# A change to a kernel

A Trainium2 kernel in raw Bass. Each change is traced through the code before it is run; then its result is given, and at the end why.

## The inputs

From the reference program:

~~~python
D_MODEL = 1024
BATCH = 1
SEQ = 1024
DEPTH = 1
DEC_BATCH = 1
DEC_SEQ = 64
PAST_LEN = 2048
CHUNK = 64
RET_HEADS = 4
RET_DK = 128
RET_DV = 128
RET_WIDTH = RET_HEADS * RET_DV
SB_HEADS = 8
SB_HEAD_DIM = 64
SB_WIDTH = SB_HEADS * SB_HEAD_DIM
MIX_WIDTH = RET_WIDTH + SB_WIDTH
IN_WIDTH = 2 * RET_HEADS * RET_DK + 2 * RET_WIDTH + 3 * SB_WIDTH
SB_BLOCK = 128
ROPE_BASE = 10000.0
N_GROUPS = 4
EXPERTS_PER_GROUP = 4
N_EXPERTS = N_GROUPS * EXPERTS_PER_GROUP
TOP_K_IN_GROUP = 2
D_EXPERT = 512
DEEPNORM_ALPHA = (2.0 * DEPTH) ** 0.25
DEEPNORM_BETA = (8.0 * DEPTH) ** -0.25
LN_EPS = 1e-5
kernel_name = 'hymba_retention_stickbreaking_hmoe_stream_step'
~~~

The reference program's inputs, by name, type and shape:

~~~text
x_prompt: float32 [1, 1024, 1024]
x_sample: float32 [1, 64, 1024]
cache_sb_k: float32 [1, 1, 8, 2048, 64]
cache_sb_v: float32 [1, 1, 8, 2048, 64]
state_ret: float32 [1, 1, 4, 128, 128]
c_prompt: float32 [1, 1024]
c_sample: float32 [1, 1024]
w_in: float32 [1, 1024, 3584]
w_out: float32 [1, 1024, 1024]
ret_norm_g: float32 [1, 512]
sb_norm_g: float32 [1, 512]
w_ada_mix: float32 [1, 1024, 3072]
b_ada_mix: float32 [1, 3072]
ln_mix_g: float32 [1, 1024]
ln_mix_b: float32 [1, 1024]
w_ada_ffn: float32 [1, 1024, 3072]
b_ada_ffn: float32 [1, 3072]
ln_ffn_g: float32 [1, 1024]
ln_ffn_b: float32 [1, 1024]
w_group: float32 [1, 1024, 4]
b_group: float32 [1, 4]
w_router: float32 [1, 1024, 16]
b_router: float32 [1, 16]
w_e_gate: float32 [1, 16, 1024, 512]
w_e_up: float32 [1, 16, 1024, 512]
w_e_down: float32 [1, 16, 512, 1024]
~~~

## The kernel

This version passes the check below. Parts that the changes do not touch are left out, as marked.

~~~python
from contextlib import ExitStack
import numpy as np
import concourse.bass as bass
from concourse import mybir
ALU = mybir.AluOpType
ACT = mybir.ActivationFunctionType
AX = mybir.AxisListType
F32 = mybir.dt.float32
BF16 = mybir.dt.bfloat16
I32 = mybir.dt.int32
P = 128
D = 1024
KC = D // P
SEQ = 1024
DEC = 64
PAST = 2048
TILES = SEQ // P + 1
LAST = TILES - 1
TOK = SEQ + DEC
RET_HEADS = 4
SB_HEADS = 8
PAIRS = SB_HEADS // 2
HD = 64
GROUPS = 4
EPG = 4
EXPERTS = 16
F = 512
FC = F // P
ALPHA = 2.0 ** 0.25
EPS = 1e-5
NEG = -1.0e30
CHUNK_SCALE = HD ** -0.5
MAX_BLOCKS = 33
LOG_GAMMA = np.log1p(-np.exp2(-5.0 - np.arange(RET_HEADS)))
STEPS_BEFORE = [0, 9, 18, 27, 39, 48, 57, 66]
C_IDENT = 0
C_CAUSAL = 128
C_NEG = C_CAUSAL + 128
C_NEGS = C_NEG + 128
C_GQ = C_NEGS + 64
C_GK = C_GQ + 4
C_TRI = C_GK + 4
C_FIRST = C_TRI + 128
C_VALID = C_FIRST + 4
C_LIMIT = C_VALID + TILES
C_MAIN = C_LIMIT + 8
C_COS = C_MAIN
C_SIN = C_COS + TILES * 64
C_END = C_SIN + TILES * 128
# ... lines 50 to 73 left out
    def __init__(self, eng, sem):
        self.eng, self.sem, self.n = eng, sem, 0
    def __call__(self, ins):
        ins.then_inc(self.sem, 1)
        self.n += 1
        self.eng.wait_ge(self.sem, self.n)
def rows_of(t):
    return P if t < LAST else DEC
# ... lines 82 to 94 left out
def stream_step(nc, a):
    (x_prompt, x_sample, cache_k, cache_v, state_ret, c_prompt, c_sample, w_in, w_out, ret_norm_g, sb_norm_g,
     w_ada_mix, b_ada_mix, ln_mix_g, ln_mix_b, w_ada_ffn, b_ada_ffn, ln_ffn_g, ln_ffn_b, w_group, b_group,
     w_router, b_router, w_e_gate, w_e_up, w_e_down, consts, y_prompt, y_sample, k_prompt, v_prompt,
     state_prompt, k_sample, v_sample, state_sample, mod_rows, x1_dram, h2_dram, y_dram) = a
    with ExitStack() as ctx:
        arena = ctx.enter_context(nc.sbuf_tensor("arena", [P, 53100], F32))
        psum = [ctx.enter_context(nc.psum_tensor(f"psum{i}", [P, 2, 512], F32)) for i in range(4)]
        def bank(i):
            return psum[i // 2][:, i % 2, :]
        def sem(name):
            return ctx.enter_context(nc.semaphore(name))
        top = [0]
        def region(n):
            off = top[0]
            top[0] += n
            return off
        def view(off, *dims, dt=F32):
            n = int(np.prod(dims))
            v = arena[:, off:off + n]
            if dt is not F32:
                v = v.bitcast(dt)
            names = "abcd"[:len(dims)]
            if len(dims) == 1:
                return v
            return v.rearrange(f"p ({' '.join(names)}) -> p {' '.join(names)}",
                               **{k: d for k, d in zip(names, dims)})
        r_const = region(C_MAIN)
        r_small = region(1550)
        r_tmp = region(2560)
        r_a = region(8704)
        r_w = region(8192)
        r_m = region(9216)
        r_sq = region(4352)
        r_b = region(17920)
        assert top[0] <= 53100, top[0]
        cst = view(r_const, C_MAIN)
        rot = view(r_sq, C_END - C_MAIN)
        ident = cst[:, C_IDENT:C_IDENT + 128]
        small = [r_small]
        def tiny(*dims, dt=F32):
            off = small[0]
            small[0] += int(np.prod(dims))
            assert small[0] <= r_small + 1550
            return view(off, *dims, dt=dt)
        half_ident = tiny(64).bitcast(BF16)
        half_neg = tiny(64).bitcast(BF16)
# ... lines 142 to 192 left out
        U = view(r_tmp, 2, 4, 128)
# ... lines 194 to 197 left out
        gate_sig = view(r_tmp, 2, 512)
# ... lines 199 to 233 left out
        s_op, s_ope, s_ve1, s_nm1, s_ve2, s_nm2 = [sem(n) for n in
            ("out_projected", "out_read", "ln_variance", "ln_shift", "ln0_variance", "ln0_shift")]
        s_xh, s_x1, s_h2a, s_h2 = sem("ln_applied"), sem("x1_ready"), sem("h_scaled"), sem("h2_ready")
# ... lines 237 to 241 left out
            ("counts_ready", "one_hots_ready", "lists_summed", "lists_ready")]
        s_e = [[sem(f"expert_{w}_in{i}") for w in ("gate", "up", "down")] for i in range(2)]
        s_edone = sem("expert_done")
        s_idx, s_hg, s_htr, s_hT = sem("index_ready"), sem("rows_gathered"), sem("rows_turned2"), sem("block_hT")
        s_gu, s_sg, s_g1, s_aT, s_yp, s_ye, s_ys = [sem(n) for n in
            ("gate_up_ready", "gate_sig", "gate_silu", "act_ready", "down_ready", "y_copied", "y_stored")]
        s_frow = sem("final_rows_in")
        s_y0 = [sem(f"y_gathered{t}") for t in range(TILES)]
        s_x1i = sem("x1_in")
        s_cve, s_crs, s_cnm, s_cxh, s_cg, s_cy = [sem(n) for n in
            ("fin_variance", "fin_first", "fin_shift", "fin_applied", "fin_gained", "fin_ready")]
        s_cacc, s_yo = sem("fin_sum"), sem("y_out")
        s_go = sem("queue_order")
        s_fill = sem("unused_rows_cleared")
        units = attention_units()
        NU = len(units)
# ... lines 258 to 263 left out
        N_OUT = n
# ... lines 265 to 276 left out
        NS = len(steps)
# ... lines 278 to 309 left out
        N_TURN = turn_no
        assert N_TURN == 27
        def ada_src(j):
            w = w_ada_mix if j < 6 else w_ada_ffn
            return w[0, :, (j % 6) * 512:(j % 6 + 1) * 512].rearrange("(k p) n -> p k n", p=P)
        def ret_pos(i):
            return i // 4, i % 4
        def gamma_chunk(t, h):
            return float(np.exp(LOG_GAMMA[h] * rows_of(t)))
# ... lines 319 to 338 left out
        def width(u):
            _, a_, i, tl, _, _ = units[u]
            return sum(64 if (i == LAST and t == 16) else 128 for t in tl)
        def scan_buf(u):
            if units[u][4]:
                return pf[:, first_no[u] % 3, :]
            return pc[:, cont_no[u] % 2, :]
# ... lines 346 to 348 left out
        x1 = view(r_b + 8192 + 4096, 2, D)
        h2 = view(r_b + 8192 + 6144, 2, D)
        h2T = view(r_b + 8192 + 8192, KC, P)
        ew = [[view(r_m, KC, F), view(r_m + 4096, KC, F), view(r_sq, FC, D)],
              [view(r_a, KC, F), view(r_a + 4096, KC, F), view(r_w, FC, D)]]
        rows8 = view(r_b, 4, D)
        hg = view(r_b + 4096, D)
        hTb = view(r_b + 5120, KC, P)
        aT = view(r_b + 6144, FC, P)
        sgb = view(r_b + 6656, 2, P)
        g1b = view(r_b + 6912, 2, P)
        yb = view(r_b + 7168, D)
        ya = [view(r_m + D * t, D) for t in range(TILES)]
        yc = [view(r_a + D * t if t < LAST else r_sq, D) for t in range(TILES)]
        x1c = [view(r_b + 8192 + D * t if t < 6 else r_w + 4096 + D * (t - 6), D) for t in range(TILES)]
        zero_rows = view(r_b + 16384, D)
        rt = [r_tmp]
        def rtiny(*dims, dt=F32):
            off = rt[0]
            rt[0] += int(np.prod(dims))
            assert rt[0] <= r_tmp + 2560
            return view(off, *dims, dt=dt)
# ... lines 371 to 400 left out
        slot_i = rtiny(2, 9, dt=I32)
        gi = rtiny(MAX_BLOCKS, dt=I32)
        tok_f = rtiny(9)
        place_oh = view(r_b, 18, P)
        past = view(r_b + 2304, 18, MAX_BLOCKS + 1)
        block_oh = view(r_b + 3072, 18, MAX_BLOCKS)
        block_tok = view(r_b + 3840, 18, MAX_BLOCKS)
        starts = view(r_b + 4608, MAX_BLOCKS + 1)
        places = view(r_b + 4672, P)
        starts_i = view(r_b + 4864, MAX_BLOCKS + 1, dt=I32)
        places_i = view(r_b + 4928, P, dt=I32)
        slot_block = view(r_b + 5120, 18)
        slot_place = view(r_b + 5184, 18)
        idc = rtiny(1, dt=I32)
        def weights_turned(act, u):
            _, _, i, tl, _, _ = units[u]
            b = bank(3 + u % 2).rearrange("p (t q) -> p t q", q=P)
            act.wait_ge(s_wt, u + 1)
            if u >= 3:
                act.wait_ge(s_pv, u - 2)
            n_full = len(tl) - (i == LAST and tl[-1] == 16)
            last = nc.scalar.activation(wT[:, u % 3, 0:n_full], b[:, 0:n_full], ACT.Copy)
            if n_full < len(tl):
                last = nc.scalar.activation(wT[0:64, u % 3, n_full], b[0:64, n_full], ACT.Copy)
            last.then_inc(s_wte, 1)
        def norm_scalars(step, G, r, col):
            c = slice(col, col + 1)
            step(G.tensor_tensor(ln_rstd[0:r, c], ln_ve[0:r, c], mhalf[0:r, 0:1], ALU.pow))
            step(G.tensor_tensor(ln_nmr[0:r, c], ln_mv[0:r, col, 0:1], ln_rstd[0:r, c], ALU.mult))
            return G.tensor_scalar(ln_nmr[0:r, c], ln_nmr[0:r, c], -1.0, None, ALU.mult)
        block = ctx.enter_context(nc.Block())
        @block.sync
        def _(sp):
# ... lines 434 to 444 left out
            def load_win(g):
                if g >= 2:
                    sp.wait_ge(s_proj, STEPS_BEFORE[g - 1])
                sp.dma_start(win[g % 2], w_in[0, :, col_of[g]:col_of[g] + 512].rearrange("(k p) n -> p k n", p=P)
                             ).then_inc(s_win[g % 2], 16)
            def load_ada(j):
                if j < 6:
                    sp.wait_ge(s_lt, 24)
                    sp.wait_ge(s_adat, 4)
                else:
                    sp.wait_ge(s_acc, 2 * (j - 5))
                sp.dma_start(ada_m[j % 2], ada_src(j)).then_inc(s_adaM[j % 2], 16)
                if j >= 6:
                    sp.wait_ge(s_rowo, 2 * (j - 5))
                b = (b_ada_mix if j < 6 else b_ada_ffn)[0:1, (j % 6) * 512:(j % 6 + 1) * 512]
                sp.dma_start(bias_row[0:1, j % 2], b).then_inc(s_bias[j % 2], 16)
# ... lines 461 to 496 left out
            def load_cache(pair):
                if pair:
                    sp.wait_ge(s_kt, 4 * pair)
                for hh in range(2):
                    sp.dma_start(kc[:, :, hh, :], cache_k[0, 0, 2 * pair + hh].rearrange("(t p) d -> p t d", p=P)
                                 ).then_inc(s_kc[0], 16)
                if pair:
                    sp.wait_ge(s_pv, per_pair * pair)
                for hh in range(2):
                    sp.dma_start(vc[:, :, hh, :], cache_v[0, 0, 2 * pair + hh].rearrange("(t p) d -> p t d", p=P)
                                 ).then_inc(s_kc[1], 16)
# ... lines 508 to 515 left out
            def mod_row(ada, s, part):
                return mod_rows[ada, s:s + 1, part * D:(part + 1) * D].to_broadcast([P, D])
# ... lines 518 to 523 left out
            def load_x(t):
                r = rows_of(t)
                if t >= 2:
                    sp.wait_ge(s_ve1, t - 1)
                src = x_prompt[0, t * P:t * P + r, :] if t < LAST else x_sample[0]
                sp.dma_start(xin[0:r, t % 2, :], src).then_inc(s_x5[t % 2], 16)
            def store_5(t):
                r = rows_of(t)
                sp.wait_ge(s_x1, t + 1)
                sp.dma_start(x1_dram[t * P:t * P + r, :], x1[0:r, t % 2, :]).then_inc(s_x1o[t % 2], 16)
                sp.wait_ge(s_h2, t + 1)
                sp.dma_start(h2_dram[t * P:t * P + r, :], h2[0:r, t % 2, :]).then_inc(s_h2o[t % 2], 16)
            load_x(0)
            load_x(1)
            def load_expert(e, k):
                for i, w in enumerate((w_e_gate, w_e_up, w_e_down)):
                    sp.dma_start(ew[k][i], w[0, e].rearrange("(k p) n -> p k n", p=P)).then_inc(s_e[k][i], 16)
            sp.wait_ge(s_mt, 24)
            load_expert(0, 0)
            for t in range(TILES):
                if t + 2 < TILES:
                    load_x(t + 2)
                store_5(t)
            sp.wait_ge(s_op, TILES)
            load_expert(1, 1)
            sp.wait_ge(s_lg, 9)
# ... lines 550 to 552 left out
            sp.wait_ge(s_h2o[1], 16 * 4)
            sp.wait_ge(s_h2, 9)
            sp.wait_ge(s_hg, 16)
            for slot, src in enumerate((mod_row(1, 0, 2), mod_row(1, 1, 2),
                                        ln_ffn_g[0].unsqueeze(0).to_broadcast([P, D]),
                                        ln_ffn_b[0].unsqueeze(0).to_broadcast([P, D]))):
                sp.dma_start(rows8[:, slot, :], src).then_inc(s_frow, 16)
            for t in range(TILES):
                r = rows_of(t)
                sp.dma_start(x1c[t][0:r], x1_dram[t * P:t * P + r, :]).then_inc(s_x1i, 16)
            sp.wait_ge(s_route, 1)
            total = sp.value_load(table[0:1, 16:17], min_val=1, max_val=MAX_BLOCKS - 1)
            with sp.Fori(total, MAX_BLOCKS) as b:
                sp.dma_start(y_dram[bass.ds(b * P, P), :], zero_rows).then_inc(s_fill, 16)
            with sp.Fori(1, EXPERTS // 2) as ee:
                for k in range(2):
                    sp.wait_ge(s_edone, 2 * ee + k - 1)
                    for i, w in enumerate((w_e_gate, w_e_up, w_e_down)):
                        src = w[0, bass.ds(2 * ee + k, 1)].rearrange("e (k p) n -> p (e k) n", p=P)
                        sp.dma_start(ew[k][i], src).then_inc(s_e[k][i], 16)
            for t in range(TILES):
                r = rows_of(t)
                sp.wait_ge(s_cy, t + 1)
                dst = y_prompt[0, t * P:t * P + r, :] if t < LAST else y_sample[0]
                sp.dma_start(dst, ya[t][0:r]).then_inc(s_yo, 16)
            sp.wait_ge(s_yo, 16 * TILES)
            sp.wait_ge(s_ko[0], 16 * 5)
# ... lines 580 to 582 left out
        def _(pe):
            pe_last = [None]
            def mm(*x, **y):
                pe_last[0] = nc.tensor.matmul(*x, **y)
                return pe_last[0]
# ... lines 588 to 701 left out
            def cache_turn(n):
                pair, q = n // 4, n % 4
                pe.wait_ge(s_kc[0], 32 * (pair + 1))
                if n:
                    pe.wait_ge(s_kte, n)
                for j in range(4):
                    last = nc.tensor.transpose(bank(7)[:, j * P:(j + 1) * P],
                                               kc[:, 4 * q + j].rearrange("p h d -> p (h d)"), ident)
                last.then_inc(s_kt, 1)
# ... lines 711 to 736 left out
            def wturn(u):
                _, _, i, tl, _, _ = units[u]
                pe.wait_ge(s_wm, u + 1)
                if u >= 2:
                    pe.wait_ge(s_wte, u - 1)
                for j, t in enumerate(tl):
                    r = 64 if (i == LAST and t == 16) else P
                    last = nc.tensor.transpose(bank(3 + u % 2)[0:r, j * P:(j + 1) * P],
                                               wgt[:, u % 3, j * P:j * P + r], ident)
                last.then_inc(s_wt, 1)
# ... lines 747 to 798 left out
            def h2_turned(t):
                r = rows_of(t)
                pe.wait_ge(s_h2, t + 1)
                if t:
                    pe.wait_ge(s_hte, t)
                for k in range(KC):
                    last = nc.tensor.transpose(psum[2][:, k // 4, (k % 4) * P:(k % 4) * P + r],
                                               h2[0:r, t % 2, k * P:(k + 1) * P], ident[0:r, 0:r])
                last.then_inc(s_ht, 1)
            def logits(t):
                r = rows_of(t)
                pe.wait_ge(s_hte, t + 1)
                if t == 0:
                    pe.wait_ge(s_router, 64)
                for k in range(KC):
                    last = mm(bank(6)[0:r, t * 20:t * 20 + 20], h2T[:, k, 0:r], router_w[:, k, :],
                              start=(k == 0), stop=(k == KC - 1))
                last.then_inc(s_lg, 1)
# ... lines 817 to 844 left out
            def block_turn(b):
                pe.wait_ge(s_hg, 16 * (b + 1))
                for k in range(KC):
                    last = nc.tensor.transpose(psum[1][:, k // 4, (k % 4) * P:(k % 4 + 1) * P],
                                               hg[:, k * P:(k + 1) * P], ident)
                last.then_inc(s_htr, 1)
            pe.wait_ge(s_route, 1)
            block_turn(0)
            with pe.Fori(0, EXPERTS // 2) as ee:
                for k in range(2):
                    first = pe.value_load(table[0:1, bass.ds(2 * ee + k, 1)], min_val=0, max_val=MAX_BLOCKS - 1)
                    end = pe.value_load(table[0:1, bass.ds(2 * ee + k + 1, 1)], min_val=1, max_val=MAX_BLOCKS - 1)
                    for i in range(3):
                        pe.wait_ge(s_e[k][i], 16 * ee + 16)
                    pe.sem_inc(s_go, 1)
                    with pe.Fori(first, end) as b:
                        pe.wait_ge(s_hT, b + 1)
                        for f in range(FC):
                            pe.wait_ge(s_aT, 4 * b + f + 1)
                            for w in range(2):
                                for c in range(KC):
                                    last = mm(bank(f % 2)[:, w * P:(w + 1) * P], ew[k][w][:, c, f * P:(f + 1) * P],
                                              hTb[:, c, :], start=(c == 0), stop=(c == KC - 1))
                            last.then_inc(s_gu, 1)
                        pe.wait_ge(s_hg, 16 * b + 32)
                        for c in range(KC):
                            last = nc.tensor.transpose(psum[1][:, c // 4, (c % 4) * P:(c % 4 + 1) * P],
                                                       hg[:, c * P:(c + 1) * P], ident)
                        last.then_inc(s_htr, 1)
                        pe.wait_ge(s_ye, b + 1)
                        for f in range(FC):
                            pe.wait_ge(s_aT, 4 * b + f + 3)
                            for hh in range(2):
                                last = mm(psum[2][:, hh, :], aT[:, f, :], ew[k][2][:, f, hh * 512:(hh + 1) * 512],
                                          start=(f == 0), stop=(f == FC - 1))
                        last.then_inc(s_yp, 1)
                    nc.tensor.transpose(bank(7)[0:64, 0:64], ident[0:64, 0:64], ident[0:64, 0:64]).then_inc(s_edone, 1)
        @block.scalar
        def _(act):
            A = nc.scalar.activation
            act.wait_ge(s_colv, 1)
            A(csig, colv[:, 0:16], ACT.Sigmoid).then_inc(s_csig, 1)
            for j in range(4):
                act.wait_ge(s_adap, j + 1)
                A(ada_rows[0:2, j * 512:(j + 1) * 512], bank(6 + j % 2)[0:2, :], ACT.Copy).then_inc(s_adae, 1)
            act.wait_ge(s_mod, 1)
            n = 0
# ... lines 892 to 899 left out
            def turned(n, g, t):
                r = rows_of(t)
                dst = (qhT, khT, None, None, None, skT)[g]
                act.wait_ge(s_tr, n + 1)
                b = bank(3 if n % 2 == 0 else 7)
                A(dst[:, :, t * P:t * P + r], b.rearrange("p (h c) -> p h c", h=4)[:, :, 0:r], ACT.Copy).then_inc(s_tre, 1)
# ... lines 906 to 965 left out
            def squares(v):
                pair, a_, i, _, _, _ = units[v]
                o = outs_before[v]
                act.wait_ge(s_ov, ov_after[o])
                r = rows_of(i)
                for hh in ((a_,) if i < LAST else (0, 1)):
                    h = 2 * pair + hh
                    if s_sq_n[0]:
                        act.wait_ge(s_sq, s_sq_n[0])
                    s_sq_n[0] += 1
                    A(sq_junk[0:r], mixed[0:r, i, 512 + h * 64:512 + h * 64 + 64], ACT.Square,
                      accum_out=sb_sq[0:r, i, h:h + 1]).then_inc(s_sq, 1)
# ... lines 978 to 1027 left out
            A(gsub, gsub, ACT.Exp).then_inc(s_rt2, 1)
            act.wait_ge(s_rt1, 2)
            A(dd, dd, ACT.Exp).then_inc(s_rt2, 1)
            act.wait_ge(s_route, 1)
            act.wait_ge(s_h2o[0], 80)
            act.wait_ge(s_h2o[1], 64)
            act.wait_ge(s_htr, 1)
            A(hTb.rearrange("p (a c) q -> p a (c q)", a=2), psum[1][:], ACT.Copy).then_inc(s_hT, 1)
            act.sem_inc(s_ye, 1)
            act.sem_inc(s_ys, 16)
            with act.Fori(0, EXPERTS // 2) as ee:
                for k in range(2):
                    first = act.value_load(table[0:1, bass.ds(2 * ee + k, 1)], min_val=0, max_val=MAX_BLOCKS - 1)
                    end = act.value_load(table[0:1, bass.ds(2 * ee + k + 1, 1)], min_val=1, max_val=MAX_BLOCKS - 1)
                    with act.Fori(first, end) as b:
                        for f in range(FC):
                            act.wait_ge(s_gu, 4 * b + f + 1)
                            act.wait_ge(s_g1, 4 * b + f + 1)
                            A(sgb[:, f % 2], bank(f % 2)[:, 0:P], ACT.Sigmoid).then_inc(s_sg, 1)
                        act.wait_ge(s_htr, b + 2)
                        A(hTb.rearrange("p (a c) q -> p a (c q)", a=2), psum[1][:], ACT.Copy).then_inc(s_hT, 1)
                        act.wait_ge(s_yp, b + 1)
                        act.wait_ge(s_ys, 16 * b + 16)
                        A(yb.rearrange("p (a c) -> p a c", a=2), psum[2][:], ACT.Copy).then_inc(s_ye, 1)
                        act.wait_ge(s_ye, b + 2)
                        act.dma_start(y_dram[bass.ds(b * P, P), :], yb).then_inc(s_ys, 16)
            for t in range(TILES + 2):
                if t < TILES:
                    r = rows_of(t)
                    act.wait_ge(s_y0[t], 32)
                    A(ya[t][0:r], ya[t][0:r], ACT.Copy, scale=w0[0:r, t:t + 1]).then_inc(s_crs, 1)
                v = t - 2
                if v >= 0:
# ... lines 1061 to 1065 left out
        def _(dve):
            V = nc.vector
            step = Steps(dve, s_dv)
            TT, TS, STT = V.tensor_tensor, V.tensor_scalar, V.scalar_tensor_tensor
            def done(ins, s, value):
                ins.then_inc(s, 1)
                dve.wait_ge(s, value)
# ... lines 1073 to 1083 left out
            def variance(src, r, dst):
                for hh in range(2):
                    step(V.bn_stats(stats[0:r, hh, :], src[:, hh * 512:(hh + 1) * 512]))
                step(V.bn_aggr(dst, stats[0:r].rearrange("p a b -> p (a b)")))
            def batch_ln(b, t0, t1_):
                dve.wait_ge(s_xb[b], 16)
                for t in range(t0, t1_):
                    variance(xt[0:rows_of(t), t, :], rows_of(t), mv[0:rows_of(t), t, :])
                r = rows_of(t0)
                done(TS(ve[0:r, t0:t1_], mv[0:r, t0:t1_, 1], EPS, None, ALU.add), s_ve, b + 1)
                dve.wait_ge(s_rstd, b + 1)
                step(STT(nmr[0:r, t0:t1_], mv[0:r, t0:t1_, 0], -1.0, rstd[0:r, t0:t1_], ALU.mult, ALU.mult))
                for t in range(t0, t1_):
                    x = xt[0:r, t, :]
                    done(TS(x, x, rstd[0:r, t:t + 1], nmr[0:r, t:t + 1], ALU.mult, ALU.add), s_xn, t + 1)
# ... lines 1099 to 1262 left out
            def variance_out(x, r, col, s, value):
                variance(x, r, ln_mv[0:r, col, :])
                done(TS(ln_ve[0:r, col:col + 1], ln_mv[0:r, col, 1:2], EPS, None, ALU.add), s, value)
# ... lines 1266 to 1293 left out
            def wide(v, n_=4):
                return v.unsqueeze(2).to_broadcast([P, 9, n_])
            def first_max(src, mx, dst):
                step(V.tensor_reduce(mx, src, AX.X, ALU.max))
                step(TT(eq, src, wide(mx), ALU.is_equal))
                step(TT(eq, eq, firsts, ALU.mult))
                step(V.tensor_reduce(eqm, eq, AX.X, ALU.max))
                step(TT(dst, eq, wide(eqm), ALU.is_equal))
# ... lines 1302 to 1359 left out
            done(V.tensor_copy(slot_i, sk_f), s_route, 1)
            dve.wait_ge(s_ids, 1)
            done(V.tensor_copy(gi, bank(2)[:, 0:MAX_BLOCKS]), s_gi, 1)
            dve.sem_inc(s_aT, 2)
            dve.sem_inc(s_g1, 2)
            with dve.Fori(0, EXPERTS // 2) as ee:
                for k in range(2):
                    first = dve.value_load(table[0:1, bass.ds(2 * ee + k, 1)], min_val=0, max_val=MAX_BLOCKS - 1)
                    end = dve.value_load(table[0:1, bass.ds(2 * ee + k + 1, 1)], min_val=1, max_val=MAX_BLOCKS - 1)
                    with dve.Fori(first, end) as b:
                        for f in range(FC):
                            dve.wait_ge(s_sg, 4 * b + f + 1)
                            TT(g1b[:, f % 2], sgb[:, f % 2], bank(f % 2)[:, 0:P], ALU.mult).then_inc(s_g1, 1)
                            dve.wait_ge(s_g1, 4 * b + f + 3)
                            TT(aT[:, f], g1b[:, f % 2], bank(f % 2)[:, P:2 * P], ALU.mult).then_inc(s_aT, 1)
                            dve.wait_ge(s_aT, 4 * b + f + 3)
            dve.wait_ge(s_frow, 64)
            dve.wait_ge(s_x1i, 16 * TILES)
            for t in range(TILES + 2):
                if t < TILES:
# ... lines 1380 to 1392 left out
        def _(pool):
            G = nc.gpsimd
# ... lines 1395 to 1427 left out
            for t in range(TILES + 1):
# ... lines 1429 to 1432 left out
                if v >= 0:
# ... lines 1434 to 1439 left out
                    step(G.tensor_tensor(h, h, rows5[0:r, 2 + s], ALU.mult))
                    G.tensor_tensor(h, h, rows5[0:r, 4 + s], ALU.add).then_inc(s_h2, 1)
            pool.wait_ge(s_h2, TILES)
            G.iota(starts_i, [[P, MAX_BLOCKS + 1]], base=0, channel_multiplier=0).then_inc(s_po, 1)
            G.iota(places_i, [[1, P]], base=0, channel_multiplier=0).then_inc(s_po, 1)
            step.n += 2
            pool.wait_ge(s_po, step.n)
            G.tensor_copy(starts, starts_i).then_inc(s_iota, 1)
            G.tensor_copy(places, places_i).then_inc(s_iota, 1)
            G.tensor_copy(tok_f, tok_i).then_inc(s_iota, 1)
            pool.wait_ge(s_route, 1)
# ... lines 1451 to 1457 left out
            with pool.Fori(1, total + 1) as b:
# ... lines 1459 to 1464 left out
                pool.indirect_dma_start(hg, None, h2_dram, bass.IndirectOffsetOnAxis(ap=idc[:, 0:1], axis=0)).then_inc(s_hg, 16)
            pool.wait_ge(s_fill, 16 * MAX_BLOCKS)
            pool.wait_ge(s_ys, 16 * total + 16)
            pool.sem_inc(s_go, 1)
            pool.wait_ge(s_edone, EXPERTS)
            pool.sem_inc(s_go, 1)
            def gather(t):
                r = rows_of(t)
                for kk, dst in enumerate((ya[t], yc[t])):
                    pool.indirect_dma_start(dst[0:r], None, y_dram,
                                            bass.IndirectOffsetOnAxis(ap=slot_i[0:r, kk, t:t + 1], axis=0)).then_inc(s_y0[t], 16)
            for t in range(3):
                gather(t)
            pool.wait_ge(s_frow, 64)
# ... lines 1479 to 1489 left out
def launch_shapes():
    return [("y_prompt", (1, SEQ, D)), ("y_sample", (1, DEC, D)), ("k_prompt", (1, 1, SB_HEADS, SEQ, HD)),
            ("v_prompt", (1, 1, SB_HEADS, SEQ, HD)), ("state_prompt", (1, 1, RET_HEADS, 128, 128)),
            ("k_sample", (1, 1, SB_HEADS, DEC, HD)), ("v_sample", (1, 1, SB_HEADS, DEC, HD)),
            ("state_sample", (1, 1, RET_HEADS, 128, 128))]
_INS = ['x_prompt', 'x_sample', 'cache_sb_k', 'cache_sb_v', 'state_ret', 'c_prompt', 'c_sample', 'w_in', 'w_out',
        'ret_norm_g', 'sb_norm_g', 'w_ada_mix', 'b_ada_mix', 'ln_mix_g', 'ln_mix_b', 'w_ada_ffn', 'b_ada_ffn',
        'ln_ffn_g', 'ln_ffn_b', 'w_group', 'b_group', 'w_router', 'b_router', 'w_e_gate', 'w_e_up', 'w_e_down']
def kernel(**inputs):
# ... lines 1499 to 1502 left out
    for name in _INS:
        arr = np.ascontiguousarray(inputs[name])
        arrays[f"in_{name}"] = arr
        args.append(nc.dram_tensor(f"in_{name}", arr.shape, mybir.dt.from_np(arr.dtype), kind="ExternalInput").ap())
    arrays["in_consts"] = shape_constants()
    args.append(nc.dram_tensor("in_consts", (P, C_END), F32, kind="ExternalInput").ap())
    for name, shape in launch_shapes():
        args.append(nc.dram_tensor(f"out_{name}", shape, F32, kind="ExternalOutput").ap())
    for name, shape, dt in (("mod_rows", (2, 2, 3 * D), F32), ("x1_rows", (TOK, D), F32), ("h2_rows", (TOK, D), F32),
                            ("expert_rows", (MAX_BLOCKS * P, D), F32)):
        args.append(nc.dram_tensor(name, shape, dt, kind="Internal").ap())
# ... lines 1514 to 1517 left out
~~~

## The check

Each version is built for the chip and then run in the instruction-level simulator with its race detector on. The run must end, and the outputs must be finite and agree with the reference within bounds. A version can fail by a data race, a semaphore race, a deadlock, NaN or inf, wrong values, a read of memory that it has not written, or a refusal by the build. The simulator fills memory that was never written with NaN and refuses most reads of bytes that still belong to an earlier tile.

## Change 1, to the kernel above

~~~diff
--- before.py
+++ after.py
@@ -6,6 +6,7 @@
 ACT = mybir.ActivationFunctionType
 AX = mybir.AxisListType
 F32 = mybir.dt.float32
+F32R = mybir.dt.float32r
 BF16 = mybir.dt.bfloat16
 I32 = mybir.dt.int32
 P = 128
@@ -31,6 +32,8 @@
 NEG = -1.0e30
 CHUNK_SCALE = HD ** -0.5
 MAX_BLOCKS = 33
+ARENA = 53104
+EXPERT_W = 2 * KC * F + FC * D
 LOG_GAMMA = np.log1p(-np.exp2(-5.0 - np.arange(RET_HEADS)))
 STEPS_BEFORE = [0, 9, 18, 27, 39, 48, 57, 66]
 C_IDENT = 0
@@ -98,7 +101,8 @@
      w_router, b_router, w_e_gate, w_e_up, w_e_down, consts, y_prompt, y_sample, k_prompt, v_prompt,
      state_prompt, k_sample, v_sample, state_sample, mod_rows, x1_dram, h2_dram, y_dram) = a
     with ExitStack() as ctx:
-        arena = ctx.enter_context(nc.sbuf_tensor("arena", [P, 53100], F32))
+        with nc.sbuf_tensor("arena", [P, ARENA], F32) as arena:
+            pass
         psum = [ctx.enter_context(nc.psum_tensor(f"psum{i}", [P, 2, 512], F32)) for i in range(4)]
         def bank(i):
             return psum[i // 2][:, i % 2, :]
@@ -119,15 +123,30 @@
                 return v
             return v.rearrange(f"p ({' '.join(names)}) -> p {' '.join(names)}",
                                **{k: d for k, d in zip(names, dims)})
-        r_const = region(C_MAIN)
-        r_small = region(1550)
+        r_const = region(608)
+        r_small = region(1552)
         r_tmp = region(2560)
         r_a = region(8704)
         r_w = region(8192)
         r_m = region(9216)
         r_sq = region(4352)
         r_b = region(17920)
-        assert top[0] <= 53100, top[0]
+        assert top[0] <= ARENA and C_MAIN <= 608, top[0]
+        split_places = [("low_odd", r_a, EXPERT_W), ("low_even", r_m, EXPERT_W), ("high", r_b, EXPERT_W),
+                        ("h_high", r_b + 12288, KC * P), ("h_low", r_b + 13312, KC * P),
+                        ("a_high", r_b + 14336, FC * P), ("a_low", r_b + 14848, FC * P)]
+        def named(places, dt):
+            named_ctx = ExitStack()
+            tensors, at = {}, 0
+            for name, off, n in places:
+                if off > at:
+                    named_ctx.enter_context(nc.sbuf_tensor(f"before_{name}", [P, off - at], F32))
+                tensors[name] = named_ctx.enter_context(nc.sbuf_tensor(name, [P, n], dt))
+                at = off + n
+            named_ctx.close()
+            return tensors
+        raw = named([("raw_odd", r_a, EXPERT_W), ("raw_even", r_m, EXPERT_W)], F32)
+        split = named(split_places, F32R)
         cst = view(r_const, C_MAIN)
         rot = view(r_sq, C_END - C_MAIN)
         ident = cst[:, C_IDENT:C_IDENT + 128]
@@ -135,7 +154,7 @@
         def tiny(*dims, dt=F32):
             off = small[0]
             small[0] += int(np.prod(dims))
-            assert small[0] <= r_small + 1550
+            assert small[0] <= r_small + 1552
             return view(off, *dims, dt=dt)
         half_ident = tiny(64).bitcast(BF16)
         half_neg = tiny(64).bitcast(BF16)
@@ -242,11 +261,13 @@
             ("counts_ready", "one_hots_ready", "lists_summed", "lists_ready")]
         s_e = [[sem(f"expert_{w}_in{i}") for w in ("gate", "up", "down")] for i in range(2)]
         s_edone = sem("expert_done")
-        s_idx, s_hg, s_htr, s_hT = sem("index_ready"), sem("rows_gathered"), sem("rows_turned2"), sem("block_hT")
-        s_gu, s_sg, s_g1, s_aT, s_yp, s_ye, s_ys = [sem(n) for n in
-            ("gate_up_ready", "gate_sig", "gate_silu", "act_ready", "down_ready", "y_copied", "y_stored")]
+        s_idx, s_hg, s_htr, s_hL = sem("index_ready"), sem("rows_gathered"), sem("rows_turned2"), sem("block_h_low")
+        s_hH, s_wH, s_wL = sem("block_h_high"), sem("weights_high"), sem("weights_low")
+        s_gu, s_sg, s_g1, s_a, s_at, s_aH, s_aL, s_yp, s_ye, s_ys = [sem(n) for n in
+            ("gate_up_ready", "gate_sig", "gate_silu", "act_ready", "act_turned", "act_high", "act_low",
+             "down_ready", "y_copied", "y_stored")]
         s_frow = sem("final_rows_in")
-        s_y0 = [sem(f"y_gathered{t}") for t in range(TILES)]
+        s_y0 = [sem(f"y_gathered{i}") for i in range(4)]
         s_x1i = sem("x1_in")
         s_cve, s_crs, s_cnm, s_cxh, s_cg, s_cy = [sem(n) for n in
             ("fin_variance", "fin_first", "fin_shift", "fin_applied", "fin_gained", "fin_ready")]
@@ -349,19 +370,30 @@
         x1 = view(r_b + 8192 + 4096, 2, D)
         h2 = view(r_b + 8192 + 6144, 2, D)
         h2T = view(r_b + 8192 + 8192, KC, P)
-        ew = [[view(r_m, KC, F), view(r_m + 4096, KC, F), view(r_sq, FC, D)],
-              [view(r_a, KC, F), view(r_a + 4096, KC, F), view(r_w, FC, D)]]
-        rows8 = view(r_b, 4, D)
-        hg = view(r_b + 4096, D)
-        hTb = view(r_b + 5120, KC, P)
-        aT = view(r_b + 6144, FC, P)
-        sgb = view(r_b + 6656, 2, P)
-        g1b = view(r_b + 6912, 2, P)
-        yb = view(r_b + 7168, D)
-        ya = [view(r_m + D * t, D) for t in range(TILES)]
-        yc = [view(r_a + D * t if t < LAST else r_sq, D) for t in range(TILES)]
-        x1c = [view(r_b + 8192 + D * t if t < 6 else r_w + 4096 + D * (t - 6), D) for t in range(TILES)]
-        zero_rows = view(r_b + 16384, D)
+        def weights(t, off=0):
+            return [t[:, off:off + 4096].rearrange("p (k n) -> p k n", k=KC),
+                    t[:, off + 4096:off + 8192].rearrange("p (k n) -> p k n", k=KC),
+                    t[:, off + 8192:off + 12288].rearrange("p (k n) -> p k n", k=FC)]
+        def chunk(w3, c):
+            if c < 4:
+                return w3[c % 2][:, :, c // 2 * 256:c // 2 * 256 + 256]
+            return w3[2][:, 2 * (c - 4):2 * (c - 4) + 2, :]
+        raw_w = [weights(raw[n]) for n in ("raw_even", "raw_odd")]
+        high_w = weights(split["high"])
+        low_w = [weights(split[n]) for n in ("low_even", "low_odd")]
+        rows8 = view(r_w + 3584, 4, D)
+        sg = view(r_w + 3584 + 4096, 2, 256)
+        h_high, h_low = [split[n][:].rearrange("p (k q) -> p k q", k=KC) for n in ("h_high", "h_low")]
+        a_high, a_low = [split[n][:].rearrange("p (k q) -> p k q", k=FC) for n in ("a_high", "a_low")]
+        h_high_f = split["h_high"][:].bitcast(F32).rearrange("p (a c) -> p a c", a=2)
+        a_high_f = split["a_high"][:].bitcast(F32).rearrange("p (k q) -> p k q", k=FC)
+        hg = view(r_b + 15360, D)
+        yb = view(r_b + 16384, D)
+        an = view(r_b + 17408, 2, 256)
+        zero_rows = view(r_m + EXPERT_W, D)
+        ya = [view(r_b + D * t, D) for t in range(TILES)]
+        yc = [view(r_a + D * t, D) for t in range(TILES)]
+        x1c = [view(r_m + D * t, D) for t in range(TILES)]
         rt = [r_tmp]
         def rtiny(*dims, dt=F32):
             off = rt[0]
@@ -401,16 +433,16 @@
         slot_i = rtiny(2, 9, dt=I32)
         gi = rtiny(MAX_BLOCKS, dt=I32)
         tok_f = rtiny(9)
-        place_oh = view(r_b, 18, P)
-        past = view(r_b + 2304, 18, MAX_BLOCKS + 1)
-        block_oh = view(r_b + 3072, 18, MAX_BLOCKS)
-        block_tok = view(r_b + 3840, 18, MAX_BLOCKS)
-        starts = view(r_b + 4608, MAX_BLOCKS + 1)
-        places = view(r_b + 4672, P)
-        starts_i = view(r_b + 4864, MAX_BLOCKS + 1, dt=I32)
-        places_i = view(r_b + 4928, P, dt=I32)
-        slot_block = view(r_b + 5120, 18)
-        slot_place = view(r_b + 5184, 18)
+        place_oh = view(r_w + 3584, 18, P)
+        past = view(r_w + 5888, 18, MAX_BLOCKS + 1)
+        block_oh = view(r_w + 6504, 18, MAX_BLOCKS)
+        block_tok = view(r_w + 7104, 18, MAX_BLOCKS)
+        starts = view(r_w + 7704, MAX_BLOCKS + 1)
+        places = view(r_w + 7740, P)
+        starts_i = view(r_w + 7868, MAX_BLOCKS + 1, dt=I32)
+        places_i = view(r_w + 7904, P, dt=I32)
+        slot_block = view(r_w + 8032, 18)
+        slot_place = view(r_w + 8052, 18)
         idc = rtiny(1, dt=I32)
         def weights_turned(act, u):
             _, _, i, tl, _, _ = units[u]
@@ -537,7 +569,7 @@
             load_x(1)
             def load_expert(e, k):
                 for i, w in enumerate((w_e_gate, w_e_up, w_e_down)):
-                    sp.dma_start(ew[k][i], w[0, e].rearrange("(k p) n -> p k n", p=P)).then_inc(s_e[k][i], 16)
+                    sp.dma_start(raw_w[k][i], w[0, e].rearrange("(k p) n -> p k n", p=P)).then_inc(s_e[k][i], 16)
             sp.wait_ge(s_mt, 24)
             load_expert(0, 0)
             for t in range(TILES):
@@ -557,9 +589,6 @@
                                         ln_ffn_g[0].unsqueeze(0).to_broadcast([P, D]),
                                         ln_ffn_b[0].unsqueeze(0).to_broadcast([P, D]))):
                 sp.dma_start(rows8[:, slot, :], src).then_inc(s_frow, 16)
-            for t in range(TILES):
-                r = rows_of(t)
-                sp.dma_start(x1c[t][0:r], x1_dram[t * P:t * P + r, :]).then_inc(s_x1i, 16)
             sp.wait_ge(s_route, 1)
             total = sp.value_load(table[0:1, 16:17], min_val=1, max_val=MAX_BLOCKS - 1)
             with sp.Fori(total, MAX_BLOCKS) as b:
@@ -569,7 +598,11 @@
                     sp.wait_ge(s_edone, 2 * ee + k - 1)
                     for i, w in enumerate((w_e_gate, w_e_up, w_e_down)):
                         src = w[0, bass.ds(2 * ee + k, 1)].rearrange("e (k p) n -> p (e k) n", p=P)
-                        sp.dma_start(ew[k][i], src).then_inc(s_e[k][i], 16)
+                        sp.dma_start(raw_w[k][i], src).then_inc(s_e[k][i], 16)
+            sp.wait_ge(s_edone, EXPERTS - 1)
+            for t in range(TILES):
+                r = rows_of(t)
+                sp.dma_start(x1c[t][0:r], x1_dram[t * P:t * P + r, :]).then_inc(s_x1i, 16)
             for t in range(TILES):
                 r = rows_of(t)
                 sp.wait_ge(s_cy, t + 1)
@@ -850,33 +883,46 @@
                 last.then_inc(s_htr, 1)
             pe.wait_ge(s_route, 1)
             block_turn(0)
+            def split_products(out, x_high, x_low, w_high, w_low, start, stop):
+                mm(out, x_high, w_high, start=start, stop=False)
+                mm(out, x_high, w_low, start=False, stop=False)
+                return mm(out, x_low, w_high, start=False, stop=stop)
             with pe.Fori(0, EXPERTS // 2) as ee:
                 for k in range(2):
                     first = pe.value_load(table[0:1, bass.ds(2 * ee + k, 1)], min_val=0, max_val=MAX_BLOCKS - 1)
                     end = pe.value_load(table[0:1, bass.ds(2 * ee + k + 1, 1)], min_val=1, max_val=MAX_BLOCKS - 1)
-                    for i in range(3):
-                        pe.wait_ge(s_e[k][i], 16 * ee + 16)
-                    pe.sem_inc(s_go, 1)
                     with pe.Fori(first, end) as b:
-                        pe.wait_ge(s_hT, b + 1)
+                        pe.wait_ge(s_hL, b + 1)
+                        for half in range(2):
+                            pe.wait_ge(s_wL, 12 * ee + 6 * k + 2 * half + 2)
+                            for w in range(2):
+                                cols = slice(half * 256, half * 256 + 256)
+                                for c in range(KC):
+                                    last = split_products(bank(half)[:, w * 256:w * 256 + 256], h_high[:, c, :],
+                                                          h_low[:, c, :], high_w[w][:, c, cols], low_w[k][w][:, c, cols],
+                                                          c == 0, c == KC - 1)
+                            last.then_inc(s_gu, 1)
+                        for half in range(2):
+                            pe.wait_ge(s_a, 2 * b + half + 1)
+                            for f in range(2):
+                                last = nc.tensor.transpose(bank(6 + half)[:, f * P:(f + 1) * P],
+                                                           an[:, half, f * P:(f + 1) * P], ident)
+                            last.then_inc(s_at, 1)
+                            if half == 0:
+                                pe.wait_ge(s_hg, 16 * b + 32)
+                                for c in range(KC):
+                                    last = nc.tensor.transpose(psum[1][:, c // 4, (c % 4) * P:(c % 4 + 1) * P],
+                                                               hg[:, c * P:(c + 1) * P], ident)
+                                last.then_inc(s_htr, 1)
+                        pe.wait_ge(s_ye, b + 1)
+                        pe.wait_ge(s_wL, 12 * ee + 6 * k + 6)
                         for f in range(FC):
-                            pe.wait_ge(s_aT, 4 * b + f + 1)
-                            for w in range(2):
-                                for c in range(KC):
-                                    last = mm(bank(f % 2)[:, w * P:(w + 1) * P], ew[k][w][:, c, f * P:(f + 1) * P],
-                                              hTb[:, c, :], start=(c == 0), stop=(c == KC - 1))
-                            last.then_inc(s_gu, 1)
-                        pe.wait_ge(s_hg, 16 * b + 32)
-                        for c in range(KC):
-                            last = nc.tensor.transpose(psum[1][:, c // 4, (c % 4) * P:(c % 4 + 1) * P],
-                                                       hg[:, c * P:(c + 1) * P], ident)
-                        last.then_inc(s_htr, 1)
-                        pe.wait_ge(s_ye, b + 1)
-                        for f in range(FC):
-                            pe.wait_ge(s_aT, 4 * b + f + 3)
+                            if f % 2 == 0:
+                                pe.wait_ge(s_aL, 2 * b + f // 2 + 1)
                             for hh in range(2):
-                                last = mm(psum[2][:, hh, :], aT[:, f, :], ew[k][2][:, f, hh * 512:(hh + 1) * 512],
-                                          start=(f == 0), stop=(f == FC - 1))
+                                cols = slice(hh * 512, hh * 512 + 512)
+                                last = split_products(psum[2][:, hh, :], a_high[:, f, :], a_low[:, f, :],
+                                                      high_w[2][:, f, cols], low_w[k][2][:, f, cols], f == 0, f == FC - 1)
                         last.then_inc(s_yp, 1)
                     nc.tensor.transpose(bank(7)[0:64, 0:64], ident[0:64, 0:64], ident[0:64, 0:64]).then_inc(s_edone, 1)
         @block.scalar
@@ -1028,33 +1074,57 @@
             A(gsub, gsub, ACT.Exp).then_inc(s_rt2, 1)
             act.wait_ge(s_rt1, 2)
             A(dd, dd, ACT.Exp).then_inc(s_rt2, 1)
+            def high_parts(k, cs, loads=None):
+                for c in cs:
+                    if loads is not None and c in (0, 1, 4):
+                        act.wait_ge(s_e[k][min(c, 2)], loads)
+                    A(chunk(high_w, c), chunk(raw_w[k], c), ACT.Copy).then_inc(s_wH, 1)
+            act.wait_ge(s_h2, TILES)
+            high_parts(0, range(6), 16)
             act.wait_ge(s_route, 1)
             act.wait_ge(s_h2o[0], 80)
             act.wait_ge(s_h2o[1], 64)
             act.wait_ge(s_htr, 1)
-            A(hTb.rearrange("p (a c) q -> p a (c q)", a=2), psum[1][:], ACT.Copy).then_inc(s_hT, 1)
+            A(h_high.rearrange("p (a c) q -> p a (c q)", a=2), psum[1][:], ACT.Copy).then_inc(s_hH, 1)
             act.sem_inc(s_ye, 1)
             act.sem_inc(s_ys, 16)
-            with act.Fori(0, EXPERTS // 2) as ee:
+            def act_pair(ee, final):
                 for k in range(2):
+                    nxt, loads = 1 - k, 16 * ee + 16 + 16 * k
+                    follows = not (final and k == 1)
                     first = act.value_load(table[0:1, bass.ds(2 * ee + k, 1)], min_val=0, max_val=MAX_BLOCKS - 1)
                     end = act.value_load(table[0:1, bass.ds(2 * ee + k + 1, 1)], min_val=1, max_val=MAX_BLOCKS - 1)
                     with act.Fori(first, end) as b:
-                        for f in range(FC):
-                            act.wait_ge(s_gu, 4 * b + f + 1)
-                            act.wait_ge(s_g1, 4 * b + f + 1)
-                            A(sgb[:, f % 2], bank(f % 2)[:, 0:P], ACT.Sigmoid).then_inc(s_sg, 1)
+                        act.wait_ge(s_gu, 2 * b + 1)
+                        A(sg[:, 0], bank(0)[:, 0:256], ACT.Sigmoid).then_inc(s_sg, 1)
+                        if follows:
+                            with act.If(b + 1 == end):
+                                high_parts(nxt, (0, 1), loads)
+                        act.wait_ge(s_gu, 2 * b + 2)
+                        A(sg[:, 1], bank(1)[:, 0:256], ACT.Sigmoid).then_inc(s_sg, 1)
+                        for half in range(2):
+                            act.wait_ge(s_at, 2 * b + half + 1)
+                            A(a_high[:, 2 * half:2 * half + 2], bank(6 + half)[:, 0:256].rearrange(
+                                "p (f q) -> p f q", f=2), ACT.Copy).then_inc(s_aH, 1)
                         act.wait_ge(s_htr, b + 2)
-                        A(hTb.rearrange("p (a c) q -> p a (c q)", a=2), psum[1][:], ACT.Copy).then_inc(s_hT, 1)
+                        A(h_high.rearrange("p (a c) q -> p a (c q)", a=2), psum[1][:], ACT.Copy).then_inc(s_hH, 1)
+                        if follows:
+                            with act.If(b + 1 == end):
+                                high_parts(nxt, (2, 3))
                         act.wait_ge(s_yp, b + 1)
                         act.wait_ge(s_ys, 16 * b + 16)
                         A(yb.rearrange("p (a c) -> p a c", a=2), psum[2][:], ACT.Copy).then_inc(s_ye, 1)
                         act.wait_ge(s_ye, b + 2)
                         act.dma_start(y_dram[bass.ds(b * P, P), :], yb).then_inc(s_ys, 16)
+                    if follows:
+                        high_parts(nxt, (4, 5), loads)
+            with act.Fori(0, EXPERTS // 2 - 1) as ee:
+                act_pair(ee, False)
+            act_pair(EXPERTS // 2 - 1, True)
             for t in range(TILES + 2):
                 if t < TILES:
                     r = rows_of(t)
-                    act.wait_ge(s_y0[t], 32)
+                    act.wait_ge(s_y0[t % 4], 32 * (t // 4 + 1))
                     A(ya[t][0:r], ya[t][0:r], ACT.Copy, scale=w0[0:r, t:t + 1]).then_inc(s_crs, 1)
                 v = t - 2
                 if v >= 0:
@@ -1360,19 +1430,44 @@
             done(V.tensor_copy(slot_i, sk_f), s_route, 1)
             dve.wait_ge(s_ids, 1)
             done(V.tensor_copy(gi, bank(2)[:, 0:MAX_BLOCKS]), s_gi, 1)
-            dve.sem_inc(s_aT, 2)
-            dve.sem_inc(s_g1, 2)
-            with dve.Fori(0, EXPERTS // 2) as ee:
+            def low_parts(k, cs, before):
+                for c in cs:
+                    dve.wait_ge(s_wH, before + c + 1)
+                    TT(chunk(low_w[k], c), chunk(raw_w[k], c), chunk(high_w, c).bitcast(F32), ALU.subtract).then_inc(s_wL, 1)
+            h_low_2 = h_low.rearrange("p (a c) q -> p a (c q)", a=2)
+            low_parts(0, (0, 1, 2), 0)
+            dve.wait_ge(s_hH, 1)
+            TT(h_low_2, psum[1][:], h_high_f, ALU.subtract).then_inc(s_hL, 1)
+            low_parts(0, (3, 4, 5), 0)
+            def dve_pair(ee, final):
                 for k in range(2):
+                    nxt, before = 1 - k, 12 * ee + 6 * k + 6
+                    follows = not (final and k == 1)
                     first = dve.value_load(table[0:1, bass.ds(2 * ee + k, 1)], min_val=0, max_val=MAX_BLOCKS - 1)
                     end = dve.value_load(table[0:1, bass.ds(2 * ee + k + 1, 1)], min_val=1, max_val=MAX_BLOCKS - 1)
                     with dve.Fori(first, end) as b:
-                        for f in range(FC):
-                            dve.wait_ge(s_sg, 4 * b + f + 1)
-                            TT(g1b[:, f % 2], sgb[:, f % 2], bank(f % 2)[:, 0:P], ALU.mult).then_inc(s_g1, 1)
-                            dve.wait_ge(s_g1, 4 * b + f + 3)
-                            TT(aT[:, f], g1b[:, f % 2], bank(f % 2)[:, P:2 * P], ALU.mult).then_inc(s_aT, 1)
-                            dve.wait_ge(s_aT, 4 * b + f + 3)
+                        for half in range(2):
+                            dve.wait_ge(s_sg, 2 * b + half + 1)
+                            TT(an[:, half], sg[:, half], bank(half)[:, 0:256], ALU.mult).then_inc(s_g1, 1)
+                            dve.wait_ge(s_g1, 2 * b + half + 1)
+                            TT(an[:, half], an[:, half], bank(half)[:, 256:512], ALU.mult).then_inc(s_a, 1)
+                            if follows and half == 0:
+                                with dve.If(b + 1 == end):
+                                    low_parts(nxt, (0, 1), before)
+                        for half in range(2):
+                            dve.wait_ge(s_aH, 2 * b + half + 1)
+                            TT(a_low[:, 2 * half:2 * half + 2], bank(6 + half)[:, 0:256].rearrange(
+                                "p (f q) -> p f q", f=2), a_high_f[:, 2 * half:2 * half + 2], ALU.subtract).then_inc(s_aL, 1)
+                        dve.wait_ge(s_hH, b + 2)
+                        TT(h_low_2, psum[1][:], h_high_f, ALU.subtract).then_inc(s_hL, 1)
+                        if follows:
+                            with dve.If(b + 1 == end):
+                                low_parts(nxt, (2, 3), before)
+                    if follows:
+                        low_parts(nxt, (4, 5), before)
+            with dve.Fori(0, EXPERTS // 2 - 1) as ee:
+                dve_pair(ee, False)
+            dve_pair(EXPERTS // 2 - 1, True)
             dve.wait_ge(s_frow, 64)
             dve.wait_ge(s_x1i, 16 * TILES)
             for t in range(TILES + 2):
@@ -1440,6 +1535,7 @@
                     step(G.tensor_tensor(h, h, rows5[0:r, 2 + s], ALU.mult))
                     G.tensor_tensor(h, h, rows5[0:r, 4 + s], ALU.add).then_inc(s_h2, 1)
             pool.wait_ge(s_h2, TILES)
+            pool.wait_ge(s_op, TILES)
             G.iota(starts_i, [[P, MAX_BLOCKS + 1]], base=0, channel_multiplier=0).then_inc(s_po, 1)
             G.iota(places_i, [[1, P]], base=0, channel_multiplier=0).then_inc(s_po, 1)
             step.n += 2
@@ -1472,7 +1568,7 @@
                 r = rows_of(t)
                 for kk, dst in enumerate((ya[t], yc[t])):
                     pool.indirect_dma_start(dst[0:r], None, y_dram,
-                                            bass.IndirectOffsetOnAxis(ap=slot_i[0:r, kk, t:t + 1], axis=0)).then_inc(s_y0[t], 16)
+                                            bass.IndirectOffsetOnAxis(ap=slot_i[0:r, kk, t:t + 1], axis=0)).then_inc(s_y0[t % 4], 16)
             for t in range(3):
                 gather(t)
             pool.wait_ge(s_frow, 64)
~~~

### Trace

**Step 1, hunks in order.**
- F32R, `ARENA = 53104` and `EXPERT_W` = 8192 + 4096 = 12288 are added.
- The arena context closes at once. `named` then allocates F32 and F32R tensors over the same addresses.
- r_const becomes 608 and r_small 1552.
- Semaphores: s_hT and s_aT go; s_hL, s_hH, s_wH, s_wL, s_a, s_at, s_aH and s_aL come. s_y0 shrinks to 4.
- Expert buffers, ya, yc, x1c, rows8, zero_rows and the routing scratch move.
- SP: x1c loads move behind `s_edone` 15.
- PE: three float32r products, tokens on output partitions, `an` transposed into banks 6 and 7.
- ACT writes high parts, DVE low parts, partly under `If(b + 1 == end)`; the last pair is peeled.
- Pool: extra `s_op` wait, `s_y0[t % 4]`.

**Step 2, space and overlays.** Starts: small 608, tmp 2160, r_a 4720, r_w 13424, r_m 21616, r_sq 30832, r_b 35184, end 53104. That is 212,416 bytes against about 208 KiB = 212,992, so it fits. C_MAIN is 605. The named starts are 18880, 86464 and 140736 bytes, all multiples of 32, so padding would not shift them. `raw_odd` ends at r_w+3584, `raw_even` at r_sq+3072, `zero_rows` at r_sq+4096 of 4352. In r_b: high to 12288, h_high 13312, h_low 14336, a_high 14848, a_low 15360, hg 16384, yb 17408, an 17920, the exact end. Whether the builder returns the freed base again is its own behaviour; nothing printed contradicts it.

**Step 3, routing scratch.** Running on from r_w+3584: place_oh to 5888, past 6500, block_oh 7098, block_tok 7698, starts 7738, places 7868, starts_i 7902, places_i 8032, slot_place 8070. None overlap. r_w has the size of an 8×1024 out-projection weight; the new `pool.wait_ge(s_op, TILES)` covers the iota writes. rows8 (3584–7680) lands on this scratch, but SP waits `s_hg` 16, which follows `s_route` and the index lists. sg (7680–8192) is written only after `s_gu`, later still.

**Step 4, can the first weight load hit live mixed data?** raw_even now reaches r_m+9216, 1024 columns beyond the old gate/up pair. SP still waits `s_mt` 24. Eight chunks times three tile groups (four tiles, four tiles, one) gives 24, the same value `s_lt` uses before ada loads; read so, 24 means all tiles. The increments are left out, so this is a reading, not proof.

**Step 5, early high parts.** ACT writes r_b..12288 after `s_h2` 9, now before `s_route`. This code follows `A(dd, dd, ACT.Exp)`, which needs the logits, so h2T and router operands are finished. Pool's last reads of rows5 precede the ninth `s_h2`. x1 starts at r_b+12288, outside high.

**Step 6, h_high over x1, h_low over its other slot.** Does the x1 store of tile 8 still read when ACT writes h_high? ACT waits `s_h2o[0]` 80 and `s_h2o[1]` 64, not s_x1o. The h2 store of each tile is issued on the SP queue after the x1 store, with the same shape, thus the same engines. The Trainium skill's DMA page says that, within one queue of one engine, a later descriptor's completion guarantees that an earlier one has finished reading, though not writing. Only the read matters for SBUF here, so the chip is safe. The race detector's view of it is less certain. a_high, a_low and hg lie over h2, whose stores are what those waits cover; yb and an lie over h2T, used up before `s_route`.

**Step 7, arithmetic.** Output [tokens, 256] = h chunkᵀ times weight columns. half 0 fills bank 0, gate 0–255 and up 256–511; the gate group ends before the up group's start, and the PSUM page says a start clears bits, not data. `an` transposed gives F blocks 2·half+f, matching `a_high[:, 2*half:2*half+2]` and down rows f. Chunks 0,1 are gate and up columns 0–255; 2,3 columns 256–511; 4,5 down. DVE subtracts in place with F32R output, so both parts are rounded by their writer. Dropping low·low is small.

**Step 8, counts.** Expert 0: s_wH and s_wL reach 6; PE waits 2, 4, 6. Expert 1: before = 6, PE waits 8, 10, 12. Pair 7, k = 1: PE's last wait is 84+6+6 = 96 = 16·6, with `follows` false after it. Loads: k = 0 waits s_e[1] at 16ee+16; k = 1 waits s_e[0] at 16ee+32. Expert e+1's load needs edone ≥ e, true while e runs, so no cycle.

**Step 9, empty expert.** Chunks 0–3 are made inside `Fori(first, end)`. With first = end they would be missing and PE would wait for ever. `end` carries min_val 1 even for expert 0, and the mean is 2176/16 = 136 rows; no printed line shows an empty expert. The risk stays with the table code, which is left out.

**Step 10, high_w reuse.** Chunks 0,1 of the next expert are written after `s_gu` 2b+1, when PE has finished half 0; 2,3 after 2b+2; 4,5 after `s_yp`. DVE's earlier reads precede PE's s_wL waits. Covered.

**Step 11, PSUM and activations.** Bank 0 is rewritten only after PE passed `s_a` 2b+1. psum[1]: PE waited `s_hL` b+1, so ACT and DVE have read it. Banks 6 and 7, including the edone transpose, follow `s_aL` 2b+2. h_high is rewritten after `s_htr` b+2, behind all gate/up products. DVE's `an` product waits s_g1 in between. At the last block, PE's `s_hg` 16b+32 is met by Pool's trip `total`.

**Step 12, tail.** x1c overwrites low_even after edone 15, when expert 14 is done. ya covers high and yc covers low_odd after edone 16. y gathers 0 and 4 share a semaphore; their spacing is partly left out, but `range(3)` leads by three tiles, which suggests that gather 4 follows tile 0's use.

**Step 13, weighing.** No certain fault appears. The riskiest new access is h_high over x1[0], closed by `act.wait_ge(s_h2o[0], 80)` and queue read order. Empty experts and the unseen tail come next. The forecast is a pass, with a data race the leading alternative.

Verdict before the run: it passes the check (chance of passing: 68 in 100).

### Result

The version passed the check.

## Why change 1 passed

A near version failed with a data race:

~~~text
PsumBankConflict: PSUM bank conflict (core 0): PE WRITE(psum3) and the earlier Activation READ(psum3) both use PSUM bank 6, partitions 0-31, and nothing orders them: the earlier instruction is Activation instruction #671 and engine PE is only synchronized with Activation instructions through #670.
Prior Instruction I-5840 : ACT Activation wait:S[act_turned]>=R[Activation_tmp_5817] out=[dt.float32r@a_high_set:[[512, 128], [1, 256]]] in=[dt.float32@psum3_set:[[1024, 128], [1, 256]], 0, 1, 0] func=ActivationFunctionType.Copy  update:S[act_high]++1
[cut]
~~~

From that version to this one:

~~~diff
--- before.py
+++ after.py
@@ -906,5 +906,5 @@
                             pe.wait_ge(s_a, 2 * b + half + 1)
                             for f in range(2):
-                                last = nc.tensor.transpose(bank(6)[:, (2 * half + f) * P:(2 * half + f + 1) * P],
+                                last = nc.tensor.transpose(bank(6 + half)[:, f * P:(f + 1) * P],
                                                            an[:, half, f * P:(f + 1) * P], ident)
                             last.then_inc(s_at, 1)
@@ -1105,5 +1105,5 @@
                         for half in range(2):
                             act.wait_ge(s_at, 2 * b + half + 1)
-                            A(a_high[:, 2 * half:2 * half + 2], bank(6)[:, half * 256:half * 256 + 256].rearrange(
+                            A(a_high[:, 2 * half:2 * half + 2], bank(6 + half)[:, 0:256].rearrange(
                                 "p (f q) -> p f q", f=2), ACT.Copy).then_inc(s_aH, 1)
                         act.wait_ge(s_htr, b + 2)
@@ -1457,5 +1457,5 @@
                         for half in range(2):
                             dve.wait_ge(s_aH, 2 * b + half + 1)
-                            TT(a_low[:, 2 * half:2 * half + 2], bank(6)[:, half * 256:half * 256 + 256].rearrange(
+                            TT(a_low[:, 2 * half:2 * half + 2], bank(6 + half)[:, 0:256].rearrange(
                                 "p (f q) -> p f q", f=2), a_high_f[:, 2 * half:2 * half + 2], ALU.subtract).then_inc(s_aL, 1)
                         dve.wait_ge(s_hH, b + 2)
~~~

The place most easily broken is the new turn of `an` through PSUM. After half 0's transposes, PE waits only on `s_hg`, for the next block's rows, and then, for half 1, `pe.wait_ge(s_a, 2 * b + half + 1)`. DVE raises `s_a`, which says nothing about ACT having finished with half 0, whose `s_at` was raised just before. So half 1's transposes may run while ACT copies half 0 into `a_high` and DVE subtracts it.

The near version put both halves in `bank(6)`, in different columns. Its message names a PE write to psum3, bank 6, and an Activation read waiting on `act_turned`, with nothing ordering them. Disjoint columns do not help: the rule, from the PSUM skill page and the message alike, is per bank and 32-partition quadrant.

`bank(6 + half)` sends half 1 to bank 7, so the overlap touches separate banks. ACT on bank 7 beside DVE on bank 6 is separate too, and DVE follows ACT on each bank through `s_aH`.

Reuse is closed by `pe.wait_ge(s_aL, 2 * b + f // 2 + 1)` at f = 0 and f = 2: DVE has finished both banks before PE reaches the next block or the `s_edone` transpose in bank 7. The chip is not run.

The trace in hindsight. The forecast was right. Step 11 bears most: its `s_aL` 2b+2 closes reuse of banks 6 and 7 by the next block. It never tests half 1's transposes against ACT's read of half 0 in the same block, the risk the near version shows; the separate banks close that.

Step 4 is false in "raw_even now reaches r_m+9216": 12288 columns end at r_m+12288, which is r_sq+3072.

Step 6 is false in "yb and an lie over h2T": h2T spans r_b+16384 to 17408, so `yb` covers it and `an` begins at 17408.

The pass settles, for the simulator and this input, the overlaid allocations, the x1 overlap and the detector's view of it, and empty experts. Steps 4, 5, 9 and 12 leaned on left-out lines.

To carry over. When a change stages successive halves through PSUM, check whether the writer of the second half waits for the readers of the first; if not, add that wait or give the halves separate banks or quadrants, since separate columns of one bank and quadrant still conflict.
